# A change to a kernel

A Trainium2 kernel in Tile for eight cores. Each change is traced through the code before it is run; then its result is given, and at the end why.

## The inputs

From the reference program:

~~~python
D_MODEL = 1024
BATCH = 1
SEQ = 512
DEPTH = 2
N_ATT_HEADS = 8
HEAD_DIM = 64
ATT_W = N_ATT_HEADS * HEAD_DIM
N_IDX_HEADS = 4
IDX_DIM = HEAD_DIM
INDEX_TOPK_MAX = 256
Q_BLOCK = 128
D_SSM = D_MODEL
SSM_HEAD_DIM = 64
N_SSM_HEADS = D_SSM // SSM_HEAD_DIM
N_GROUPS = 2
D_STATE = 128
CONV_K = 4
CHUNK = 128
CONV_CH = D_SSM + 2 * N_GROUPS * D_STATE
ROPE_THETA = 10000.0
EPS = 1e-6
NEG = -1e30
IN_SIZES = (ATT_W, HEAD_DIM, HEAD_DIM, ATT_W,
            N_IDX_HEADS * IDX_DIM, IDX_DIM, N_IDX_HEADS,
            D_SSM, CONV_CH, N_SSM_HEADS,
            D_MODEL, D_MODEL)
N_IN = sum(IN_SIZES)
kernel_name = 'hybrid_dsa_ssd_gated_merge_adaln'
_drawn_inputs = setup_float32
def setup_float32(seed: int = 0) -> dict:
    key = jax.random.key(0)
    ks = jax.random.split(key, 16)
    f32 = jnp.float32
    x = jax.random.normal(ks[0], (BATCH, SEQ, D_MODEL), f32)
    c = jax.random.normal(ks[1], (BATCH, D_MODEL), f32)
    w_ada = jax.random.normal(ks[2], (DEPTH, D_MODEL, 3 * D_MODEL), f32) * (0.5 * D_MODEL ** -0.5)
    b_ada = jax.random.normal(ks[3], (DEPTH, 3 * D_MODEL), f32) * 0.02
    norm_g = 1.0 + 0.05 * jax.random.normal(ks[4], (DEPTH, D_MODEL), f32)
    w_in = jax.random.normal(ks[5], (DEPTH, D_MODEL, N_IN), f32) * D_MODEL ** -0.5
    conv_w = jax.random.normal(ks[6], (DEPTH, CONV_K, CONV_CH), f32) * CONV_K ** -0.5
    conv_b = jax.random.normal(ks[7], (DEPTH, CONV_CH), f32) * 0.02
    dt0 = jnp.exp(jax.random.uniform(ks[8], (DEPTH, N_SSM_HEADS), f32, math.log(1e-3), math.log(1e-1)))
    dt_bias = dt0 + jnp.log(-jnp.expm1(-dt0))
    a_log = jnp.log(jax.random.uniform(ks[9], (DEPTH, N_SSM_HEADS), f32, 1.0, 16.0))
    d_skip = 1.0 + 0.1 * jax.random.normal(ks[10], (DEPTH, N_SSM_HEADS), f32)
    ssm_norm_g = 1.0 + 0.05 * jax.random.normal(ks[11], (DEPTH, D_SSM), f32)
    w_branch_a = jax.random.normal(ks[12], (DEPTH, ATT_W, D_MODEL), f32) * ATT_W ** -0.5
    w_branch_s = jax.random.normal(ks[13], (DEPTH, D_SSM, D_MODEL), f32) * D_SSM ** -0.5
    w_out = jax.random.normal(ks[14], (DEPTH, D_MODEL, D_MODEL), f32) * D_MODEL ** -0.5
    final_g = 1.0 + 0.05 * jax.random.normal(ks[15], (D_MODEL,), f32)
    return {'x': x, 'c': c, 'w_ada': w_ada, 'b_ada': b_ada, 'norm_g': norm_g, 'w_in': w_in,
            'conv_w': conv_w, 'conv_b': conv_b, 'dt_bias': dt_bias, 'a_log': a_log, 'd_skip': d_skip,
            'ssm_norm_g': ssm_norm_g, 'w_branch_a': w_branch_a, 'w_branch_s': w_branch_s,
            'w_out': w_out, 'final_g': final_g}
def setup_float32(seed=0):
    import zlib
    import numpy as np
    out = dict(_drawn_inputs(seed))
    spreads = {}
    factors = {'b_ada': 2.943, 'norm_g': 3.164, 'conv_b': 8.0, 'd_skip': 3.542, 'ssm_norm_g': 4.864}
    for name, (base, spread) in spreads.items():
        noise = np.random.default_rng([zlib.crc32(name.encode()), seed]).standard_normal(out[name].shape)
        drawn = base * np.exp(spread * noise) if base else spread * noise
        out[name] = __import__('jax').numpy.asarray(drawn.astype(out[name].dtype))
    for name, factor in factors.items():
        out[name] = (out[name] * factor).astype(out[name].dtype)
    return out
def setup_inputs():
    return {k: jnp.asarray(v).astype(jnp.bfloat16) for k, v in setup_float32(0).items()}
~~~

## The kernel

This version passes the check below.

~~~python
import numpy as np
import ml_dtypes
from concourse import mybir, bass
A = mybir.AluOpType
F = mybir.ActivationFunctionType
AX = mybir.AxisListType
BF = mybir.dt.bfloat16
F32 = mybir.dt.float32
F32R = mybir.dt.float32r
G8 = [list(range(8))]
def input_shard_spec():
    s = ("core_a", "core_b", "hbm")
    return {"x": (None, s, None), "w_ada": (None, None, s)}
def _tables():
    L, hd = 512, 64
    inv = 10000.0 ** (-np.arange(0, hd, 2, dtype=np.float32) / hd)
    ang = np.arange(L, dtype=np.float32)[:, None] * inv.astype(np.float32)[None, :]
    ang = np.concatenate([ang, ang], -1)
    cos, sin = np.cos(ang), np.sin(ang)
    sgn = np.concatenate([-np.ones(32), np.ones(32)]).astype(np.float32)
    rope = np.stack([cos, sin * sgn[None]], 1).astype(np.float32)
    ropeT = np.stack([cos.T, (sin * sgn[None]).T], 1)
    causal = np.where(np.arange(L)[None] <= np.arange(L)[:, None], -1e-30 * np.arange(L)[None], -1e30).astype(np.float32)
    k = np.arange(128)
    c = np.zeros((128, 5, 128), np.float32)
    c[:, 0] = np.eye(128)
    c[:, 1] = k[:, None] > k[None]
    c[:, 2] = k[:, None] <= k[None]
    c[:, 3] = np.where((k[:, None] % 64) == (k[None] % 64), -1e30, 0.0)
    c[:, 4] = np.where(k[:, None] > k[None], -1e30, 0.0)
    return rope, ropeT.astype(np.float32), causal, c
def kernel(tc, ins, outs):
    nc = tc.nc
    V, S, T, P, SY = nc.vector, nc.scalar, nc.tensor, nc.gpsimd, nc.sync
    rope_np, ropeT_np, causal_np, cst_np = _tables()
    rope_d = nc.inline_tensor(rope_np, "rope_tab")
    ropeT_d = nc.inline_tensor(ropeT_np, "ropeT_tab")
    causal_d = nc.inline_tensor(causal_np, "causal_tab")
    cst_d = nc.inline_tensor(cst_np.astype(ml_dtypes.bfloat16), "cst_tab")
    idf_d = nc.inline_tensor(np.eye(128, dtype=np.float32), "idf_tab")
    out = outs[0]
    pid = SY.partition_id()
    grpA = nc.scalar.partition_id() // 4
    w_in, conv_w, conv_b = ins["w_in"], ins["conv_w"], ins["conv_b"]
    from contextlib import ExitStack
    with ExitStack() as es:
        cp = es.enter_context(tc.sbuf_pool(name="const", bufs=1))
        wp = es.enter_context(tc.sbuf_pool(name="w", bufs=1))
        ap = es.enter_context(tc.sbuf_pool(name="act", bufs=1))
        pc = es.enter_context(tc.psum_pool(name="pc", bufs=4))
        pss = es.enter_context(tc.psum_pool(name="ps", bufs=4))
        def cps(name):
            return pc.tile([128, 512], F32, name=name, tag="c")
        def sps(name):
            return pss.tile([128, 512], F32, name=name, tag="s")
        def exchange(stream, *items):
            with tc.collective(replica_groups=G8, shared_outs=[d for d, *_ in items], sems=len(items), stream=stream) as cc:
                for i, (d, s_, kind, pat) in enumerate(items):
                    cc.remote_dma_broadcast_einops(d, s_, remote_sem=cc.sems[i], **{kind: pat})
                for i, (d, *_) in enumerate(items):
                    cc.wait_inc(cc.sems[i], 16, acquire=[d])
        AG = ("repeat", "R p f -> S p R f")
        A2A = ("rearrange", "R p (S f) -> S p R f")
        def load(dst, src, step):
            for k in range(0, dst.shape[1], step):
                SY.dma_start(out=dst[:, k:k + step], in_=src[:, k:k + step])
        def kp(src):
            return src.rearrange("(k p) n -> p k n", p=128)
        stg = cp.tile([72, 128], BF, name="stg")
        stb = cp.tile([48, 128], BF, name="stb")
        brow = cp.tile([1, 2, 3, 128], BF, name="brow")
        cst = cp.tile([128, 5, 128], BF, name="cst")
        SY.dma_start(out=stg[0:8, :], in_=ins["c"].rearrange("o (k p) -> (o k) p", p=128))
        SY.dma_start(out=cst[:, 0], in_=cst_d[:, 0, :])
        wada = [wp.tile([128, 8, 384], BF, name=f"wada{l}", tag="wada", bufs=1) for l in range(2)]
        load(wada[0], kp(ins["w_ada"][0]), 4)
        xr = ap.tile([64, 1024], BF, name="xr", tag="fc", bufs=5)
        S.dma_start(out=xr[:], in_=ins["x"][0])
        identf_t = cp.tile([128, 128], F32, name="identf")
        S.dma_start(out=identf_t[:], in_=idf_d[:, :])
        S.dma_start(out=stg[8:24, :], in_=ins["norm_g"].rearrange("l (k p) -> (l k) p", p=128))
        S.dma_start(out=stg[24:72, :], in_=ins["b_ada"].rearrange("l (k p) -> (l k) p", p=128))
        S.dma_start(out=cst[:, 1:5], in_=cst_d[:, 1:5, :])
        grp = pid // 4
        offs = [pid * 128, 1024 + grp * 128, 1280 + grp * 128]
        hp = cp.tile([128, 3, 2, 2], BF, name="hp")
        rope = cp.tile([64, 2, 64], F32, name="rope")
        causal = cp.tile([128, 256], F32, name="causal")
        ropeT = cp.tile([64, 2, 512], F32, name="ropeT")
        W = [{}, {}]
        def load_loc(l):
            w = W[l]
            wl = kp(w_in[l])
            w["loc"] = wp.tile([128, 8, 468], BF, name="wloc", tag="wloc", bufs=1)
            load(w["loc"][:, :, 0:324], wl[:, :, 1152:1476], 4)
            load(w["loc"][:, :, 324:452], wl[:, :, 512:640], 8)
            load(w["loc"][:, :, 452:468], wl[:, :, 4036:4052], 8)
        def load_bc(l):
            W[l]["bc"] = wp.tile([128, 8, 512], BF, name="wbc", tag="wbc", bufs=1)
            load(W[l]["bc"], kp(w_in[l])[:, :, 3524:4036], 4)
        def load_col(l, a, b):
            if a == 0:
                W[l]["col"] = wp.tile([128, 8, 640], BF, name="wcol", tag="wcol", bufs=1)
            for c0, o, n in [(0, 2500 + pid * 128, 128), (128, 1476 + pid * 128, 128), (256, pid * 64, 64), (320, 640 + pid * 64, 64),
                             (384, 4052 + pid * 128, 128), (512, 5076 + pid * 128, 128)][a:b]:
                load(W[l]["col"][:, :, c0:c0 + n], kp(w_in[l])[:, :, bass.ds(o, n)], 8 if l == 0 else 4)
        def load_out(l, nm):
            src = {"s": "w_branch_s", "a": "w_branch_a", "o": "w_out"}[nm]
            sv = kp(ins[src][l])
            t = wp.tile([128, sv.shape[1], 1024], BF, name="w" + nm, tag="wa" if nm == "a" else "wso", bufs=1)
            W[l][nm] = t
            for k in range(sv.shape[1]):
                for hf in range(2):
                    SY.dma_start(out=t[:, k, hf * 512:hf * 512 + 512], in_=sv[:, k, hf * 512:hf * 512 + 512])
        load_loc(0)
        SY.dma_start(out=rope[:], in_=rope_d[bass.ds(pid * 64, 64), :, :])
        gscr = cp.tile([1, 8], F32, name="gscr")
        gscb = cp.tile([1, 8], BF, name="gscb")
        def gate_on(apx):
            SY.dma_start(out=gscr[0:1, 0:1] if apx.dtype == F32 else gscb[0:1, 0:2], in_=apx)
        identf = identf_t[:]
        identb = cst[:, 0, :]
        u1b, t2b, negdup = cst[:, 1, :], cst[:, 2, :], cst[:, 3, :]
        onesf_t = cp.tile([128, 128], F32, name="onesf")
        P.memset(onesf_t[:], 1.0)
        onesf = onesf_t[:]
        maskz = cp.tile([128, 2, 256], BF, name="maskz")
        P.memset(maskz[:], 0.0)
        onesb = cp.tile([1, 512], BF, name="onesb")
        V.memset(onesb[:], 1.0)
        def trans(dst_ps, src, ident):
            T.transpose(dst_ps, src, ident)
        xT_ps = pc.tile([128, 8, 64], BF, name="xT_ps", tag="c")
        for k in range(8):
            trans(xT_ps[:, k], xr[:, k * 128:(k + 1) * 128], identb[0:64, 0:64])
        xT = ap.tile([128, 8, 64], F32, name="xT", tag="xT", bufs=2)
        V.tensor_copy(xT[:], xT_ps[:])
        sqr = ap.tile([64, 1024], BF, name="sqr", tag="fc", bufs=5)
        ssq0 = cp.tile([64, 1], F32, name="ssq0")
        S.activation(sqr[:], xr[:], F.Square, accum_out=ssq0[:])
        pT = pc.tile([128, 128], BF, name="pT", tag="c")
        trans(pT[:, 0:8], stg[0:8, :], identb[0:8, 0:8])
        cT = cp.tile([128, 8], F32, name="cT")
        V.tensor_copy(cT[:], pT[:, 0:8])
        th = cp.tile([128, 8], F32, name="th")
        S.activation(th[:], cT[:], F.Tanh, scale=0.5)
        sc = cp.tile([128, 8], F32, name="sc")
        V.tensor_scalar(th[:], th[:], 1.0, 0.5, A.add, A.mult)
        V.tensor_tensor(sc[:], th[:], cT[:], A.mult)
        schl = cp.tile([128, 8, 2], BF, name="schl")
        V.tensor_copy(schl[:, :, 0], sc[:])
        V.tensor_tensor(schl[:, :, 1], sc[:], schl[:, :, 0], A.subtract)
        moda = []
        def modulation(l):
            mps = pss.tile([128, 6], F32, name="mps", tag="s")
            for m in range(3):
                for k in range(8):
                    T.matmul(mps[:, m * 2:m * 2 + 2], lhsT=wada[l][:, k, m * 128:(m + 1) * 128], rhs=schl[:, k, :], start=(k == 0), stop=(k == 7))
            modl = cp.tile([128, 3], F32, name=f"modl{l}")
            V.tensor_reduce(modl[:], mps[:].rearrange("p (a b) -> p a b", b=2), axis=AX.X, op=A.add)
            ma = cp.tile([128, 8, 3], F32, name=f"moda{l}")
            exchange("m", (ma[:], modl[:], *AG))
            moda.append(ma)
        modulation(0)
        gate_on(moda[0][0:1, 0, 0:1])
        load_bc(0)
        prT_ps = pc.tile([128, 72], BF, name="prT_ps", tag="c")
        trans(prT_ps[:], stg[:], identb[0:72, 0:72])
        prT = cp.tile([128, 72], F32, name="prT")
        V.tensor_copy(prT[:], prT_ps[:])
        mod = cp.tile([128, 2, 24], F32, name="mod")
        A1 = cp.tile([128, 2, 8], F32, name="A1")
        gate = cp.tile([128, 2, 8], F32, name="gate")
        def mod_finish(l):
            V.tensor_tensor(mod[:, l].rearrange("p (r m) -> p r m", m=3), moda[l][:],
                            prT[:, 24 + 24 * l:48 + 24 * l].rearrange("p (r m) -> p r m", m=3), A.add)
            V.scalar_tensor_tensor(A1[:, l], mod[:, l, 8:16], 1.0, prT[:, 8 + 8 * l:16 + 8 * l], A.add, A.mult)
            V.tensor_scalar(gate[:, l], mod[:, l, 16:24], 0.5, None, A.mult)
        def late_params():
            ps_ = pc.tile([128, 48], BF, name="prB_ps", tag="c")
            trans(ps_[:], stb[:], identb[0:48, 0:48])
            V.tensor_copy(prB[:], ps_[:])
            V.tensor_copy(hpf[:], hp[:])
            S.activation(hpf[:, 1], hpf[:, 1], F.Exp)
            V.tensor_scalar(hpf[:, 1], hpf[:, 1], -1.0, None, A.mult)
            V.tensor_copy(Dc[0:64, :], hpf[0:64, 2, :, 0])
            V.tensor_copy(Dc[64:128, :], hpf[64:128, 2, :, 1])
            V.tensor_scalar(browh[:], brow[:], 0.5, None, A.mult)
        prB = cp.tile([128, 48], F32, name="prB")
        hpf = cp.tile([128, 3, 2, 2], F32, name="hpf")
        Dc = cp.tile([128, 2], F32, name="Dc")
        browh = cp.tile([1, 2, 3, 128], BF, name="browh")
        mhalf = cp.tile([128, 1], F32, name="mhalf")
        V.memset(mhalf[:], -0.5)
        def rs_bcast(ms_of, n, width, name):
            ms = ap.tile([64, width], F32, name=name + "ms", tag="ms")
            V.tensor_scalar(ms[:], ms_of, 1.0 / n, 1e-6, A.mult, A.add)
            rs = ap.tile([64, width], F32, name=name + "rs", tag="rs")
            P.tensor_tensor(rs[:], ms[:], mhalf[0:64, :].to_broadcast([64, width]), A.pow)
            return rs
        def bcast_rows(rs, width, name):
            rb = cps(name + "rb")
            for j in range(width):
                T.matmul(rb[:, j * 64:(j + 1) * 64], lhsT=rs[:, j:j + 1].to_broadcast([64, 128]), rhs=identf[0:64, 0:64], start=True, stop=True)
            return rb
        def colsum(sq, groups, name):
            rd = ap.tile([128, groups, 64], F32, name=name + "rd", tag="rd")
            V.tensor_reduce(rd[:], sq[:].rearrange("p (g k) f -> p g f k", g=groups), axis=AX.X, op=A.add)
            ssp = cps(name + "ss")
            for j in range(groups):
                T.matmul(ssp[0:64, j:j + 1], lhsT=rd[:, j], rhs=onesf[:, 0:1], start=True, stop=True)
            return ssp[0:64, 0:groups]
        def bc(apx):
            return apx.unsqueeze(2).to_broadcast([128, apx.shape[1], 64])
        def xnorm(xT, name):
            sq = ap.tile([128, 8, 64], F32, name="sq", tag="fc", bufs=5)
            S.activation(sq[:], xT[:], F.Square)
            return rs_bcast(colsum(sq, 1, name), 1024, 1, name)
        def split_hl(src, dst):
            V.tensor_copy(dst[:, 0], src)
            V.tensor_tensor(dst[:, 1], src, dst[:, 0], A.subtract)
        def projT(ps_tile, wt, c0, ncol, kk, rhs, np_):
            for c in range(ncol):
                n = 0
                for ps in range(np_):
                    for k in range(kk):
                        T.matmul(ps_tile[:, c * 64:(c + 1) * 64], lhsT=wt[:, k, c0 + c * 128:c0 + (c + 1) * 128], rhs=rhs[:, ps, k], start=(n == 0), stop=(n == np_ * kk - 1))
                        n += 1
        for l in range(2):
            hp_prec = l == 0
            AD = F32 if hp_prec else BF
            SD = F32R if hp_prec else BF
            npass = 2 if hp_prec else 1
            w = W[l]
            rs = rs_bcast(ssq0[:], 1024, 1, "n0") if l == 0 else xnorm(xT, "n1")
            if l == 0:
                rb = bcast_rows(rs, 1, "n0")
                xh = ap.tile([128, 8, 64], F32, name="xh", tag="fc", bufs=5)
                V.tensor_tensor(xh[:], xT[:], rb[:, 0:64].unsqueeze(1).to_broadcast([128, 8, 64]), A.mult)
                mod_finish(0)
            else:
                rb = bcast_rows(rs, 1, "n1")
                xh = ap.tile([128, 8, 64], F32, name="xh", tag="fc", bufs=5)
                V.tensor_tensor(xh[:], xT[:], rb[:, 0:64].unsqueeze(1).to_broadcast([128, 8, 64]), A.mult)
            h = ap.tile([128, 8, 64], F32, name="h", tag="fc", bufs=5)
            hl = ap.tile([128, 2, 8, 64], BF, name="hl", tag="hl")
            for e, a, b in ((V, 0, 4), (P, 4, 6)):
                e.tensor_tensor(h[:, a:b], xh[:, a:b], bc(A1[:, l, a:b]), A.mult)
                e.tensor_tensor(h[:, a:b], h[:, a:b], bc(mod[:, l, a:b]), A.add)
            for k in (6, 7):
                S.activation(h[:, k], xh[:, k], F.Identity, bias=mod[:, l, k:k + 1], scale=A1[:, l, k:k + 1])
            V.tensor_copy(hl[:, 0, 0:4], h[:, 0:4])
            S.activation(hl[:, 0, 4:8], h[:, 4:8], F.Copy)
            V.tensor_tensor(hl[:, 1], h[:], hl[:, 0], A.subtract)
            hall = [ap.tile([128, 8, 8, 64], BF, name=f"hall{i}", tag=f"hall{i}") for i in range(npass)]
            exchange("h", *[(hall[i][:].rearrange("p r k f -> p r (k f)"), hl[:, i].rearrange("p k f -> p (k f)"), *AG) for i in range(npass)])
            if l == 0:
                gate_on(hall[1][0:1, 0, 0, 0:2])
                load_col(0, 0, 2)
                for i in range(3):
                    SY.dma_start(out=stb[24 + i * 8:32 + i * 8, :], in_=conv_w.rearrange("l t c -> (l t) c")[:, bass.ds(offs[i], 128)])
                    SY.dma_start(out=brow[0:1, :, i, :], in_=conv_b[:, bass.ds(offs[i], 128)].unsqueeze(0))
                for i, n in enumerate(("dt_bias", "a_log", "d_skip")):
                    SY.dma_start(out=hp[:, i], in_=ins[n][:, bass.ds(pid * 2, 2)].unsqueeze(0).to_broadcast([128, 2, 2]))
                SY.dma_start(out=stb[0:16, :], in_=ins["ssm_norm_g"].rearrange("l (k p) -> (l k) p", p=128))
                SY.dma_start(out=stb[16:24, :], in_=ins["final_g"].rearrange("(k p) -> k p", p=128))
                for hf in range(2):
                    SY.dma_start(out=causal[hf * 64:hf * 64 + 64, :], in_=causal_d[bass.ds(pid * 64, 64), hf * 256:hf * 256 + 256])
                SY.dma_start(out=ropeT[:], in_=ropeT_d[:, :, :])
                load_col(0, 2, 6)
            loc = cps("loc")
            for ps in range(2):
                for k in range(8):
                    T.matmul(loc[0:64, 0:468], lhsT=hl[:, ps, k], rhs=w["loc"][:, k], start=(ps + k == 0), stop=(ps + k == 8))
            bcp = sps("bcp")
            projT(bcp, w["bc"], 0, 4, 8, hl, npass)
            def rope_rows(dst, src, nh, tag):
                s3 = src.rearrange("p (h d) -> p h d", d=64)
                B = ap.tile([64, nh, 64], F32, name="ropeB", tag=tag)
                V.tensor_tensor(dst, s3, rope[:, 0:1, :].to_broadcast([64, nh, 64]), A.mult)
                V.tensor_tensor(B[:, :, 0:32], s3[:, :, 32:64], rope[:, 1:2, 0:32].to_broadcast([64, nh, 32]), A.mult)
                V.tensor_tensor(B[:, :, 32:64], s3[:, :, 0:32], rope[:, 1:2, 32:64].to_broadcast([64, nh, 32]), A.mult)
                V.tensor_tensor(dst, dst, B[:], A.add)
            qk = ap.tile([64, 6, 64], F32, name="qk", tag="qk")
            rope_rows(qk[:, 0:5], loc[0:64, 0:320], 5, "ropeB5")
            V.tensor_copy(qk[:, 5], qk[:, 4])
            wi = ap.tile([128, 4], F32, name="wi", tag="wi")
            dtl = ap.tile([128, 16], F32, name="dtl", tag="dtl")
            for hf in range(2):
                V.tensor_scalar(wi[hf * 64:hf * 64 + 64], loc[0:64, 320:324], 0.0625, None, A.mult)
                V.tensor_copy(dtl[hf * 64:hf * 64 + 64], loc[0:64, 452:468])
            tp = cps("tp")
            trans(tp[:, 0:64], qk[:, 4:6].rearrange("p a b -> p (a b)"), identf[0:64, 0:64])
            trans(tp[:, 64:128], qk[:, 0:2].rearrange("p a b -> p (a b)"), identf[0:64, 0:64])
            trans(tp[:, 128:192], qk[:, 2:4].rearrange("p a b -> p (a b)"), identf[0:64, 0:64])
            kiT = ap.tile([128, 64], F32, name="kiT", tag="kiT")
            V.tensor_copy(kiT[:], tp[:, 0:64])
            qiT = ap.tile([128, 2, 64], F32, name="qiT", tag="qiT")
            V.tensor_copy(qiT[:].rearrange("p a b -> p (a b)"), tp[:, 64:192])
            kia = ap.tile([128, 8, 64], F32, name="kia", tag="kia")
            dta = ap.tile([128, 8, 2], F32, name="dta", tag="dta")
            exchange("ki", (kia[:], kiT[:], *AG), (dta[:], dtl[:], *A2A))
            kr = ap.tile([64, 2, 64], F32, name="kr", tag="kr")
            rope_rows(kr[:, 0:1], loc[0:64, 324:388], 1, "ropeB1")
            V.tensor_copy(kr[:, 1], kr[:, 0])
            vd = ap.tile([128, 64], AD, name="vd", tag="vd")
            for hf in range(2):
                V.tensor_copy(vd[hf * 64:hf * 64 + 64, :], loc[0:64, 388:452])
            idl = identf if hp_prec else identb
            kvp = pss.tile([128, 64], F32, name="kvp", tag="s")
            trans(kvp[:], kr[:].rearrange("p a b -> p (a b)"), identf[0:64, 0:64])
            khl = ap.tile([128, 2, 64], BF, name="khl", tag="khl")
            split_hl(kvp[:], khl[:])
            kall = [ap.tile([128, 8, 64], BF, name=f"kall{i}", tag=f"kall{i}") for i in range(npass)]
            va = ap.tile([128, 8, 64], AD, name="va", tag="va")
            exchange("kv", *[(kall[i][:], khl[:, i], *AG) for i in range(npass)], (va[:], vd[:], *AG))
            bcl = ap.tile([128, 256], AD, name="bcl", tag="bcl")
            S.activation(bcl[:], bcp[:, 0:256], F.Copy)
            bca = ap.tile([128, 8, 256], AD, name="bca", tag="big")
            exchange("bc", (bca[:], bcl[:], *AG))
            if l == 0:
                late_params()
                gate_on(kall[0][0:1, 0, 0:2])
                load(wada[1], kp(ins["w_ada"][1]), 2)
                load_out(0, "s")
                load_out(0, "a")
            vv = ap.tile([128, 4, 64], AD, name="vv", tag="vv")
            for hf in range(2):
                P.tensor_copy(vv[hf * 64:hf * 64 + 64], va[hf * 64:hf * 64 + 64].rearrange("p (t e) f -> p t e f", e=2)[:, :, hf])
            def cstart(i, name):
                pp = sps(name)
                for k in range(8):
                    T.matmul(pp[:], lhsT=w["col"][:, k, i * 128:(i + 1) * 128], rhs=hall[0][:, :, k, :], start=(k == 0), stop=(k == 7 and npass == 1))
                return pp
            def cend(pp, i):
                if npass == 2:
                    for k in range(8):
                        T.matmul(pp[:], lhsT=w["col"][:, k, i * 128:(i + 1) * 128], rhs=hall[1][:, :, k, :], start=False, stop=(k == 7))
            def cproj(i, name):
                pp = cstart(i, name)
                cend(pp, i)
                return pp
            def conv(i, src, odt):
                xp = ap.tile([128, 515], SD, name=f"xp{i}", tag="xp", bufs=2)
                P.memset(xp[:, 0:3].bitcast(F32) if hp_prec else xp[:, 0:3], 0.0)
                S.activation(xp[:, 3:515] if i == 0 else xp[:, 3:515].rearrange("p (r f) -> p r f", f=64), src, F.Copy)
                dg = ap.tile([128, 4, 128], SD, name="dg", tag="dg", bufs=2)
                col = 24 + i * 8 + l * 4
                for t in range(4):
                    P.tensor_scalar(dg[:, t], identf, prB[:, col + t:col + t + 1], 0.5, A.mult, A.mult)
                cv = sps(f"cv{i}")
                for t in range(4):
                    T.matmul(cv[:], lhsT=dg[:, t], rhs=xp[:, t:t + 512], start=(t == 0), stop=False)
                T.matmul(cv[:], lhsT=browh[0:1, l, i], rhs=onesb[0:1, :], start=False, stop=True)
                tt = ap.tile([128, 512], F32, name="tt", tag="fs", bufs=4)
                S.activation(tt[:], cv[:], F.Tanh)
                o = ap.tile([128, 512], odt, name=f"cvo{i}", tag=f"cvo{i}")
                V.scalar_tensor_tensor(o[:], tt[:], 1.0, cv[:], A.add, A.mult)
                return o
            xsp = cstart(0, "xsp")
            zp = cstart(1, "zp")
            dots = [cps(f"dot{b}") for b in range(2)]
            for j in range(2):
                for b in range(2):
                    for hf in range(2):
                        T.matmul(dots[b][hf * 64:hf * 64 + 64, j * 256:j * 256 + 256], lhsT=qiT[b * 64:b * 64 + 64, j, :],
                                 rhs=kia[b * 64:b * 64 + 64, hf * 4:hf * 4 + 4].rearrange("p r f -> p (r f)"), start=True, stop=True)
            rl = []
            for b in range(2):
                r = ap.tile([128, 2, 256], F32, name="relu", tag="relu", bufs=2)
                S.activation(r[:].rearrange("p j f -> p (j f)"), dots[b][:], F.Relu)
                rl.append(r)
            score = None
            for hh in range(4):
                ns = ap.tile([128, 256], F32, name="score", tag="score", bufs=2)
                V.scalar_tensor_tensor(ns[:], rl[hh % 2][:, hh // 2], wi[:, hh:hh + 1], causal[:] if score is None else score[:], A.mult, A.add)
                score = ns
            ml = ap.tile([128, 128], F32, name="ml", tag="ml")
            cur = score
            for i in range(16):
                V.max(ml[:, i * 8:i * 8 + 8], cur[:])
                if i < 15:
                    nx = ap.tile([128, 256], F32, name="work", tag="work", bufs=2)
                    V.match_replace(nx[:], ml[:, i * 8:i * 8 + 8], cur[:], -3e38)
                    cur = nx
            mlB = ap.tile([64, 128], F32, name="mlB", tag="mlB")
            V.tensor_copy(mlB[:], ml[64:128, ::-1])
            V.tensor_tensor(mlB[:], mlB[:], ml[0:64, :], A.max)
            Tm = ap.tile([64, 1], F32, name="Tm", tag="Tm")
            V.tensor_reduce(Tm[:], mlB[:], axis=AX.X, op=A.min)
            Td = ap.tile([128, 1], F32, name="Td", tag="Td")
            for hf in range(2):
                V.tensor_scalar(Td[hf * 64:hf * 64 + 64], Tm[:], -1e29, None, A.max)
            for hf in range(2):
                V.tensor_scalar(maskz[hf * 64:hf * 64 + 64, hf], score[hf * 64:hf * 64 + 64], Td[hf * 64:hf * 64 + 64], None, A.is_lt)
            dx = ap.tile([128, 4, 2], F32, name="dx", tag="dx")
            for hf in range(2):
                hs = slice(hf * 64, hf * 64 + 64)
                V.tensor_tensor(dx[hs], dta[hs].rearrange("p (c e) h -> p c e h", e=2)[:, :, hf], hpf[hs, 0, l].unsqueeze(1).to_broadcast([64, 4, 2]), A.add)
            da = ap.tile([128, 4, 2], F32, name="da", tag="da")
            S.activation(da[:], dx[:], F.Abs)
            S.activation(da[:], da[:], F.Exp, scale=-1.0)
            S.activation(da[:], da[:], F.Ln, bias=1.0)
            dt = ap.tile([128, 4, 2], F32, name="dt", tag="dt")
            V.scalar_tensor_tensor(dt[:], dx[:], 0.0, da[:], A.max, A.add)
            adt = ap.tile([128, 4, 2], F32, name="adt", tag="adt")
            V.tensor_tensor(adt[:], dt[:], hpf[:, 1, l].unsqueeze(1).to_broadcast([128, 4, 2]), A.mult)
            ahl = ap.tile([128, 2, 4, 2], BF, name="ahl", tag="ahl")
            split_hl(adt[:], ahl[:])
            nap = cps("nap")
            for i in range(2):
                T.matmul(nap[:, 0:8], lhsT=t2b, rhs=ahl[:, i].rearrange("p c h -> p (c h)"), start=(i == 0), stop=(i == 1))
            nacs = ap.tile([128, 4, 2], F32, name="nacs", tag="nacs")
            V.tensor_scalar(nacs[:].rearrange("p c h -> p (c h)"), nap[:, 0:8], -1.0, None, A.mult)
            E = []
            for hh in range(2):
                sg = cps("sg")
                e = ap.tile([128, 4, 128], F32, name="E", tag="ex", bufs=4)
                for c in range(4):
                    sl = slice(c * 128, c * 128 + 128)
                    for i in range(2):
                        T.matmul(sg[:, sl], lhsT=ahl[:, i, c, hh:hh + 1].to_broadcast([128, 128]), rhs=t2b, start=(i == 0), stop=False)
                    T.matmul(sg[:, sl], lhsT=identb, rhs=cst[:, 4, :], start=False, stop=True)
                    S.activation(e[:, c], sg[:, sl], F.Exp, bias=nacs[:, c, hh:hh + 1])
                E.append(e)
            ac = cps("ac")
            for hh in range(2):
                for c in range(4):
                    for i in range(2):
                        T.matmul(ac[hh * 64:hh * 64 + 64, c * 128:c * 128 + 128], lhsT=ahl[:, i, c, hh:hh + 1].to_broadcast([128, 64]), rhs=t2b, start=(i == 0), stop=(i == 1))
            X = ap.tile([128, 512], F32, name="X", tag="ex", bufs=4)
            S.activation(X[:], ac[:], F.Exp)
            cdp = cps("cdp")
            T.matmul(cdp[:, 0:8], lhsT=onesf, rhs=adt[:].rearrange("p c h -> p (c h)"), start=True, stop=True)
            cd = ap.tile([128, 4, 2], F32, name="cd", tag="cd")
            S.activation(cd[:].rearrange("p c h -> p (c h)"), cdp[:, 0:8], F.Exp)
            cend(xsp, 0)
            xs = conv(0, xsp[:], F32)
            Bt = conv(1, bca[:, :, bass.ds(grpA * 64, 64)], SD)
            Ct = conv(2, bca[:, :, bass.ds(grpA * 64 + 128, 64)], SD)
            cend(zp, 1)
            tt = ap.tile([128, 512], F32, name="tt", tag="fs", bufs=4)
            S.activation(tt[:], zp[:], F.Tanh, scale=0.5)
            zc = ap.tile([128, 512], F32, name="zc", tag="fs", bufs=4)
            S.activation(zc[:], zp[:], F.Copy)
            sz = ap.tile([128, 512], F32, name="sz", tag="sz")
            P.tensor_tensor(sz[:], tt[:], zc[:], A.mult)
            P.tensor_tensor(sz[:], sz[:], zc[:], A.add)
            cb = sps("cb")
            for c in range(4):
                sl = slice(c * 128, c * 128 + 128)
                T.matmul(cb[:, sl], lhsT=Bt[:, sl], rhs=Ct[:, sl], start=True, stop=True)
            cbs = ap.tile([128, 512], F32, name="cbs", tag="fs", bufs=4)
            S.activation(cbs[:], cb[:], F.Copy)
            M = []
            for hh in range(2):
                m = ap.tile([128, 4, 128], SD, name="M", tag="mr", bufs=4)
                (V, P)[hh].tensor_tensor(m[:].rearrange("p c l -> p (c l)"), (cb, cbs)[hh][:], E[hh][:].rearrange("p c l -> p (c l)"), A.mult)
                M.append(m)
            xtp = sps("xtp")
            for c in range(4):
                trans(xtp[:, c * 128:c * 128 + 128], xs[:, c * 128:c * 128 + 128], identf)
            xdz = ap.tile([128, 4, 2, 128], SD, name="xdz", tag="xdz")
            P.memset(xdz[:].bitcast(F32) if hp_prec else xdz[:], 0.0)
            xd2 = ap.tile([128, 4, 128], BF, name="xd2", tag="xd2")
            x4 = xtp[:].rearrange("p (c h d) -> p c h d", c=4, h=2)
            for hh in range(2):
                xv = xdz[:, :, hh, hh * 64:hh * 64 + 64]
                V.tensor_tensor(xv, x4[:, :, hh], dt[:, :, hh:hh + 1].to_broadcast([128, 4, 64]), A.mult)
                V.tensor_tensor(xd2[:, :, hh * 64:hh * 64 + 64], xv, E[hh][:, :, 127:128].to_broadcast([128, 4, 64]), A.mult)
            BtR = Bt
            btp = pss.tile([128, 512], F32 if hp_prec else BF, name="btp", tag="s")
            for c in range(3):
                if hp_prec:
                    trans(btp[:, c * 128:c * 128 + 128], Bt[:, c * 128:c * 128 + 128].bitcast(F32), identf)
                else:
                    trans(btp[:, c * 128:c * 128 + 128], Bt[:, c * 128:c * 128 + 128], identb)
            bk = ap.tile([128, 3, 128], BF, name="bk", tag="bk")
            S.activation(bk[:].rearrange("p c n -> p (c n)"), btp[:, 0:384], F.Copy)
            stp = sps("stp")
            for c in range(3):
                T.matmul(stp[:, c * 128:c * 128 + 128], lhsT=bk[:, c], rhs=xd2[:, c], start=True, stop=True)
            pv = None
            prev = []
            for c in range(3):
                pn = ap.tile([128, 128], SD, name="pv", tag="pv", bufs=3)
                for hh in range(2):
                    hs = slice(hh * 64, hh * 64 + 64)
                    if pv is None:
                        V.tensor_copy(pn[:, hs], stp[:, c * 128 + hh * 64:c * 128 + hh * 64 + 64])
                    else:
                        V.scalar_tensor_tensor(pn[:, hs], pv[:, hs], cd[:, c, hh:hh + 1], stp[:, c * 128 + hh * 64:c * 128 + hh * 64 + 64], A.mult, A.add)
                pv = pn
                prev.append(pn)
            yo = sps("yo")
            for c in range(3):
                sl = slice(c * 128 + 128, c * 128 + 256)
                T.matmul(yo[:, sl], lhsT=prev[c][:], rhs=Ct[:, sl], start=True, stop=True)
            yp = sps("yp")
            for c in range(4):
                sl = slice(c * 128, c * 128 + 128)
                for hh in range(2):
                    T.matmul(yp[:, sl], lhsT=xdz[:, c, hh], rhs=M[hh][:, c], start=(hh == 0), stop=(hh == 1))
            y1 = ap.tile([128, 512], F32, name="y1", tag="fs", bufs=4)
            V.scalar_tensor_tensor(y1[:], xs[:], Dc[:, l:l + 1], yp[:], A.mult, A.add)
            yx = ap.tile([128, 384], F32, name="yx", tag="fs", bufs=4)
            V.tensor_tensor(yx[:], X[:, 128:512], yo[:, 128:512], A.mult)
            V.tensor_tensor(y1[:, 128:512], y1[:, 128:512], yx[:], A.add)
            y2 = ap.tile([128, 512], F32, name="y2", tag="y2")
            V.scalar_tensor_tensor(y2[:], y1[:], 0.5, sz[:], A.mult, A.mult)
            yg = ap.tile([128, 8, 64], F32, name="yg", tag="yg")
            exchange("y", (yg[:], y2[:], *A2A))
            qp = cproj(2, "qp")
            qs = ap.tile([128, 512], BF, name="qs", tag="qs")
            rot = ap.tile([64, 512], F32, name="rot", tag="fs", bufs=4)
            for hf in range(2):
                S.activation(rot[hf * 32:hf * 32 + 32, :], qp[32 - hf * 32:64 - hf * 32, :], F.Copy)
            q1 = ap.tile([64, 512], F32, name="q1", tag="fs", bufs=4)
            V.tensor_tensor(q1[:], qp[0:64, :], ropeT[:, 0, :], A.mult)
            P.tensor_tensor(rot[:], rot[:], ropeT[:, 1, :], A.mult)
            P.tensor_tensor(q1[:], q1[:], rot[:], A.add)
            S.activation(qs[0:64, :], q1[:], F.Copy)
            V.tensor_tensor(qs[64:128, :], q1[:], qs[0:64, :], A.subtract)
            tga = ap.tile([64, 512], F32, name="tga", tag="fs", bufs=4)
            S.activation(tga[:], qp[64:128, :], F.Tanh, scale=0.5)
            gsr = ap.tile([64, 512], AD, name="gsr", tag="mr", bufs=4)
            V.scalar_tensor_tensor(gsr[:], tga[:], 1.0, qp[64:128, :], A.add, A.mult)
            qall = ap.tile([128, 8, 64], BF, name="qall", tag="qall")
            gar = ap.tile([64, 8, 64], AD, name="gar", tag="gar")
            exchange("q", (qall[:], qs[:], *A2A), (gar[:], gsr[:], *A2A))
            sga = ap.tile([128, 4, 64], AD, name="sga", tag="sga")
            for hf in range(2):
                P.tensor_copy(sga[hf * 64:hf * 64 + 64], gar[:].rearrange("p (k e) f -> p k e f", e=2)[:, :, hf])
            glt = []
            for i in range(2):
                gp = cproj(3 + i, f"gp{i}")
                tg = ap.tile([128, 512], AD, name=f"tg{i}", tag="mr", bufs=4)
                S.activation(tg[:], gp[:], F.Tanh, scale=0.5)
                glt.append(tg)
            gts = ap.tile([128, 2, 8, 64], AD, name="gts", tag="big")
            exchange("g", *[(gts[:, i], glt[i][:], *A2A) for i in range(2)])
            if l == 0:
                modulation(1)
                mod_finish(1)
                load_loc(1)
                load_bc(1)
                load_col(1, 0, 6)
                load_out(0, "o")
                for nm in "sao":
                    load_out(1, nm)
            pr = []
            for g in range(4):
                lg = cps(f"lg{g}")
                for i in range(npass):
                    T.matmul(lg[:], lhsT=qall[:, 2 * g:2 * g + 2, :].rearrange("p a b -> p (a b)"), rhs=kall[i][:].rearrange("p r f -> p (r f)"), start=(i == 0), stop=False)
                T.matmul(lg[:], lhsT=negdup, rhs=maskz[:].rearrange("p a b -> p (a b)"), start=False, stop=True)
                mx = ap.tile([128, 1], F32, name="mx", tag="mx", bufs=2)
                V.reduce_max(mx[:], lg[:], axis=AX.X)
                V.tensor_scalar(mx[:], mx[:], -0.125, None, A.mult)
                p = ap.tile([128, 512], AD, name="p", tag="ex", bufs=4)
                sm = ap.tile([128, 1], F32, name="sm", tag="sm", bufs=2)
                S.activation(p[:], lg[:], F.Exp, bias=mx[:], scale=0.125, accum_out=sm[:])
                rc = ap.tile([128, 1], F32, name="rc", tag="rc", bufs=2)
                V.reciprocal(rc[:], sm[:])
                V.tensor_scalar(p[:], p[:], rc[:], None, A.mult)
                pr.append(p)
            ysq = ap.tile([128, 8, 64], F32, name="ysq", tag="fs", bufs=4)
            S.activation(ysq[:], yg[:], F.Square)
            yb = bcast_rows(rs_bcast(colsum(ysq, 2, f"y{l}"), 512, 2, f"y{l}"), 2, f"y{l}")
            yn = ap.tile([128, 8, 64], F32, name="yn", tag="fs", bufs=4)
            V.tensor_tensor(yn[:], yg[:], bc(prB[:, 8 * l:8 + 8 * l]), A.mult)
            for g in range(2):
                V.tensor_tensor(yn[:, g * 4:g * 4 + 4], yn[:, g * 4:g * 4 + 4], yb[:, g * 64:g * 64 + 64].unsqueeze(1).to_broadcast([128, 4, 64]), A.mult)
            ynhl = ap.tile([128, 2, 8, 64], BF, name="ynhl", tag="ynhl")
            split_hl(yn[:], ynhl[:])
            ysp = sps("ysp")
            projT(ysp, w["s"], 0, 8, 8, ynhl, npass)
            m2 = ap.tile([128, 512], F32, name="m2", tag="y2")
            V.scalar_tensor_tensor(m2[:], gts[:, 1].rearrange("p k f -> p (k f)"), 1.0, ysp[:], A.add, A.mult)
            op = pss.tile([128, 256], F32, name="op", tag="s")
            pts = []
            for t in range(4):
                ptp = pc.tile([128, 512], AD, name="ptp", tag="c")
                for g in range(4):
                    trans(ptp[:, g * 128:(g + 1) * 128], pr[g][:, t * 128:(t + 1) * 128], idl)
                pt = ap.tile([128, 512], AD, name="pt", tag="mr", bufs=4)
                if t % 2:
                    S.activation(pt[:], ptp[:], F.Copy)
                else:
                    V.tensor_copy(pt[:], ptp[:])
                pts.append(pt)
            for e in range(2):
                for t in range(4):
                    T.matmul(op[e * 64:e * 64 + 64, :], lhsT=vv[:, t], rhs=pts[t][:].rearrange("p (g e f) -> p g e f", g=4, e=2)[:, :, e, :], start=(t == 0), stop=(t == 3))
            og = ap.tile([128, 4, 64], F32, name="og", tag="og")
            V.scalar_tensor_tensor(og[:].rearrange("p j f -> p (j f)"), op[:], 0.5, sga[:].rearrange("p j f -> p (j f)"), A.mult, A.mult)
            oghl = ap.tile([128, 2, 4, 64], BF, name="oghl", tag="oghl")
            split_hl(og[:], oghl[:])
            yap = cps("yap")
            projT(yap, w["a"], 0, 8, 4, oghl, npass)
            mg = ap.tile([128, 8, 64], F32, name="mg", tag="fc", bufs=5)
            mgf = mg[:].rearrange("p k f -> p (k f)")
            V.scalar_tensor_tensor(mgf, gts[:, 0].rearrange("p k f -> p (k f)"), 1.0, yap[:], A.add, A.mult)
            V.tensor_tensor(mgf, mgf, m2[:], A.add)
            mghl = ap.tile([128, 2, 8, 64], BF, name="mghl", tag="mghl")
            split_hl(mg[:], mghl[:])
            xop = cps("xop")
            projT(xop, w["o"], 0, 8, 8, mghl, npass)
            xt = ap.tile([128, 8, 64], F32, name="xt", tag="fc", bufs=5)
            V.tensor_tensor(xt[:], xop[:].rearrange("p (k f) -> p k f", k=8), bc(gate[:, l]), A.mult)
            xn = ap.tile([128, 8, 64], F32, name="xT", tag="xT", bufs=2)
            V.tensor_tensor(xn[:], xt[:], xT[:], A.add)
            xT = xn
        rsf = xnorm(xT, "fin")
        fh = ap.tile([128, 8, 64], F32, name="fh", tag="fc", bufs=5)
        V.tensor_tensor(fh[:], xT[:], bc(prB[:, 16:24]), A.mult)
        orow = ap.tile([64, 1024], BF, name="orow", tag="relu", bufs=2)
        for half in range(2):
            fp = cps("fp")
            for k in range(4):
                trans(fp[0:64, k * 128:(k + 1) * 128], fh[:, half * 4 + k], identf)
            if half:
                S.activation(orow[:, half * 512:(half + 1) * 512], fp[0:64, :], F.Copy, scale=rsf[:])
            else:
                V.tensor_scalar(orow[:, half * 512:(half + 1) * 512], fp[0:64, :], rsf[:], None, A.mult)
        oall = ap.tile([64, 8, 1024], BF, name="oall", tag="hall0")
        exchange("h", (oall[:], orow[:], *AG))
        SY.dma_start(out=out[0].rearrange("(r p) f -> p r f", p=64), in_=oall[:])
~~~

## The check

Each version is built for the chip and then run in the instruction-level simulator with its race detector on. The run must end, and the outputs must be finite and agree with the reference within bounds. A version can fail by a data race, a semaphore race, a deadlock, NaN or inf, wrong values, a read of memory that it has not written, or a refusal by the build. The simulator fills memory that was never written with NaN and refuses most reads of bytes that still belong to an earlier tile. Tile gives a tile its slot at its first write; tiles of one tag take their slots in the order in which the code first writes them, while other ready work may be reordered; a deadlock over slots is found when the kernel is built. The race detector takes semaphore waits and drains, with what follows from them, as order. Queue order serves between TensorE's matmuls and transposes, except in the row-tile case below; on another engine it does not order a compute instruction's write after an earlier compute instruction's read, whatever the distance. It also counts as data races, when nothing orders them, two engines on one PSUM bank and 32-partition quadrant, reads included; two matmuls from different row tiles of one tiling mode into one bank and quadrant; and two Pool instructions in which different Q7 cores both read or both write the same 16 partitions, the cores being counted from each operand's start partition. A wait on an engine's compute instruction covers its earlier compute instructions. Most reads of SBUF or PSUM bytes last written under another tensor's name are refused, padding included.

## Change 1, to the kernel above

~~~diff
--- before.py
+++ after.py
@@ -49,6 +49,7 @@
         ap = es.enter_context(tc.sbuf_pool(name="act", bufs=1))
         pc = es.enter_context(tc.psum_pool(name="pc", bufs=4))
         pss = es.enter_context(tc.psum_pool(name="ps", bufs=4))
+        es.enter_context(tc.manual_schedule(engines={mybir.EngineType.SP}))
         def cps(name):
             return pc.tile([128, 512], F32, name=name, tag="c")
         def sps(name):
@@ -104,6 +105,10 @@
             for c0, o, n in [(0, 2500 + pid * 128, 128), (128, 1476 + pid * 128, 128), (256, pid * 64, 64), (320, 640 + pid * 64, 64),
                              (384, 4052 + pid * 128, 128), (512, 5076 + pid * 128, 128)][a:b]:
                 load(W[l]["col"][:, :, c0:c0 + n], kp(w_in[l])[:, :, bass.ds(o, n)], 8 if l == 0 else 4)
+        gscr = cp.tile([1, 8], F32, name="gscr")
+        gscb = cp.tile([1, 8], BF, name="gscb")
+        def gate_on(apx):
+            SY.dma_start(out=gscr[0:1, 0:1] if apx.dtype == F32 else gscb[0:1, 0:2], in_=apx)
         def load_out(l, nm):
             src = {"s": "w_branch_s", "a": "w_branch_a", "o": "w_out"}[nm]
             sv = kp(ins[src][l])
@@ -112,12 +117,10 @@
             for k in range(sv.shape[1]):
                 for hf in range(2):
                     SY.dma_start(out=t[:, k, hf * 512:hf * 512 + 512], in_=sv[:, k, hf * 512:hf * 512 + 512])
+                if k % 2 == 1:
+                    gate_on(t[0:1, k - 1, 0:2])
         load_loc(0)
         SY.dma_start(out=rope[:], in_=rope_d[bass.ds(pid * 64, 64), :, :])
-        gscr = cp.tile([1, 8], F32, name="gscr")
-        gscb = cp.tile([1, 8], BF, name="gscb")
-        def gate_on(apx):
-            SY.dma_start(out=gscr[0:1, 0:1] if apx.dtype == F32 else gscb[0:1, 0:2], in_=apx)
         identf = identf_t[:]
         identb = cst[:, 0, :]
         u1b, t2b, negdup = cst[:, 1, :], cst[:, 2, :], cst[:, 3, :]
@@ -294,33 +297,37 @@
             trans(tp[:, 64:128], qk[:, 0:2].rearrange("p a b -> p (a b)"), identf[0:64, 0:64])
             trans(tp[:, 128:192], qk[:, 2:4].rearrange("p a b -> p (a b)"), identf[0:64, 0:64])
             kiT = ap.tile([128, 64], F32, name="kiT", tag="kiT")
-            V.tensor_copy(kiT[:], tp[:, 0:64])
+            ki_ins = V.tensor_copy(kiT[:], tp[:, 0:64])
             qiT = ap.tile([128, 2, 64], F32, name="qiT", tag="qiT")
             V.tensor_copy(qiT[:].rearrange("p a b -> p (a b)"), tp[:, 64:192])
             kia = ap.tile([128, 8, 64], F32, name="kia", tag="kia")
             dta = ap.tile([128, 8, 2], F32, name="dta", tag="dta")
-            exchange("ki", (kia[:], kiT[:], *AG), (dta[:], dtl[:], *A2A))
             kr = ap.tile([64, 2, 64], F32, name="kr", tag="kr")
             rope_rows(kr[:, 0:1], loc[0:64, 324:388], 1, "ropeB1")
             V.tensor_copy(kr[:, 1], kr[:, 0])
-            vd = ap.tile([128, 64], AD, name="vd", tag="vd")
+            kvs = ap.tile([128, 128], AD, name="kvs", tag="kvs")
+            vd = kvs[:, 64:128]
+            kvf = kvs[:].bitcast(BF) if hp_prec else kvs[:]
             for hf in range(2):
                 V.tensor_copy(vd[hf * 64:hf * 64 + 64, :], loc[0:64, 388:452])
             idl = identf if hp_prec else identb
-            kvp = pss.tile([128, 64], F32, name="kvp", tag="s")
-            trans(kvp[:], kr[:].rearrange("p a b -> p (a b)"), identf[0:64, 0:64])
-            khl = ap.tile([128, 2, 64], BF, name="khl", tag="khl")
-            split_hl(kvp[:], khl[:])
-            kall = [ap.tile([128, 8, 64], BF, name=f"kall{i}", tag=f"kall{i}") for i in range(npass)]
-            va = ap.tile([128, 8, 64], AD, name="va", tag="va")
-            exchange("kv", *[(kall[i][:], khl[:, i], *AG) for i in range(npass)], (va[:], vd[:], *AG))
+            kvp = cps("kvp")[:, 0:64]
+            trans(kvp, kr[:].rearrange("p a b -> p (a b)"), identf[0:64, 0:64])
+            V.tensor_copy(kvf[:, 0:64], kvp)
+            if hp_prec:
+                V.tensor_tensor(kvf[:, 64:128], kvp, kvf[:, 0:64], A.subtract)
+            kva = ap.tile([128, 8, 128], AD, name="kva", tag="kva")
+            kab = kva[:].bitcast(BF) if hp_prec else kva[:]
+            kall = [kab[:, :, i * 64:i * 64 + 64] for i in range(npass)]
+            va = kva[:, :, 64:128]
             bcl = ap.tile([128, 256], AD, name="bcl", tag="bcl")
             S.activation(bcl[:], bcp[:, 0:256], F.Copy)
             bca = ap.tile([128, 8, 256], AD, name="bca", tag="big")
-            exchange("bc", (bca[:], bcl[:], *AG))
+            exchange("ki", (kia[:], kiT[:], *AG), (dta[:], dtl[:], *A2A), (kva[:], kvs[:], *AG), (bca[:], bcl[:], *AG))
             if l == 0:
-                late_params()
-                gate_on(kall[0][0:1, 0, 0:2])
+                with tc.issue_after(ki_ins.ins):
+                    late_params()
+                gate_on(kva[0:1, 0, 0:1])
                 load(wada[1], kp(ins["w_ada"][1]), 2)
                 load_out(0, "s")
                 load_out(0, "a")
@@ -516,11 +523,12 @@
             for hf in range(2):
                 S.activation(rot[hf * 32:hf * 32 + 32, :], qp[32 - hf * 32:64 - hf * 32, :], F.Copy)
             q1 = ap.tile([64, 512], F32, name="q1", tag="fs", bufs=4)
-            V.tensor_tensor(q1[:], qp[0:64, :], ropeT[:, 0, :], A.mult)
+            S.activation(q1[:], qp[0:64, :], F.Copy)
             P.tensor_tensor(rot[:], rot[:], ropeT[:, 1, :], A.mult)
+            P.tensor_tensor(q1[:], q1[:], ropeT[:, 0, :], A.mult)
             P.tensor_tensor(q1[:], q1[:], rot[:], A.add)
             S.activation(qs[0:64, :], q1[:], F.Copy)
-            V.tensor_tensor(qs[64:128, :], q1[:], qs[0:64, :], A.subtract)
+            P.tensor_tensor(qs[64:128, :], q1[:], qs[0:64, :], A.subtract)
             tga = ap.tile([64, 512], F32, name="tga", tag="fs", bufs=4)
             S.activation(tga[:], qp[64:128, :], F.Tanh, scale=0.5)
             gsr = ap.tile([64, 512], AD, name="gsr", tag="mr", bufs=4)
@@ -552,7 +560,7 @@
             for g in range(4):
                 lg = cps(f"lg{g}")
                 for i in range(npass):
-                    T.matmul(lg[:], lhsT=qall[:, 2 * g:2 * g + 2, :].rearrange("p a b -> p (a b)"), rhs=kall[i][:].rearrange("p r f -> p (r f)"), start=(i == 0), stop=False)
+                    T.matmul(lg[:], lhsT=qall[:, 2 * g:2 * g + 2, :].rearrange("p a b -> p (a b)"), rhs=kall[i], start=(i == 0), stop=False)
                 T.matmul(lg[:], lhsT=negdup, rhs=maskz[:].rearrange("p a b -> p (a b)"), start=False, stop=True)
                 mx = ap.tile([128, 1], F32, name="mx", tag="mx", bufs=2)
                 V.reduce_max(mx[:], lg[:], axis=AX.X)
~~~

### Trace

1. The hunks, in diff order.
   - `manual_schedule` on SP: the sync queue follows code order.
   - `gscr`, `gscb` and `gate_on` move up. `load_out` gains a gate after every odd `k`.
   - `V.tensor_copy(kiT...)` is named `ki_ins`. The "ki", "kv" and "bc" exchanges become one with four items.
   - `vd`, `khl`, `kall` and `va` become views of `kvs` and `kva`. `kvp` moves from tag "s" to tag "c".
   - `late_params` goes under `issue_after`, and the gate reads `kva`.
   - `q1` is filled by ScalarE, and its multiply and the low half of `qs` go to Pool.
   - The logits take `rhs=kall[i]` without the rearrange.

2. Does the moved gate scratch have a reader before a writer? `gscr` and `gscb` are only destinations of `gate_on`, never sources, and the closure is defined before `load_out` is called. Shapes: `t[0:1, k - 1, 0:2]` is BF, two elements into `gscb[0:1, 0:2]`. `kva[0:1, 0, 0:1]` in layer 0 is F32, one element into `gscr[0:1, 0:1]`. Both fit. Repeated writes of one scratch are write-after-write, which Tile orders by semaphore. Row `k-1` is written by the two `hf` DMAs just before, and the gate's read covers the first of them.

3. Can SP in code order block itself? The queue is, after the loads of `c` into `stg[0:8, :]` and of `cst[:, 0]`: `wada[0]`, `load_loc(0)`, `rope`, gate on `moda[0]`, `load_bc(0)`, gate on `hall[1]`, `load_col(0,..)` with the parameter loads, gate on `kva`, `wada[1]`, s and a of layer 0, then the layer 1 loads, "o" of layer 0, and s, a, o of layer 1.
   - Gate on `moda[0]` needs `wada[0]` and `c`, both earlier.
   - Gate on `hall[1]` needs `x` (scalar queue) and `moda[0]`; nothing later on SP.
   - Gate on `kva` needs the merged exchange, hence `w["loc"]`, `rope` and `w["bc"]`, all earlier on SP.

4. Weight slots, one per tag. `load_out(0, "o")` (tag wso) waits for `projT(ysp, w["s"]...)` of layer 0, fed by `col` and `s`, both earlier. `load_out(1, "s")` waits for `xop`, which needs "o" of layer 0, just before it. `load_out(1, "a")` waits for `yap`. `load_out(1, "o")` waits for `ysp` of layer 1, whose weights `loc`, `bc`, `col` and `s` are all earlier. The added gates wait only on rows already issued, and the only later `SY.dma_start` is the output. One open point: if the collective issued its remote DMAs or ready signals from SP, layer 1's exchanges would stand behind `load_out(1, "o")` and a cycle would form. The printed code does not show the issuing engine; the Trainium skill does not say which engine sends these. No printed line puts them on SP.

5. Bytes of the packed tile, layer 0. `kvs` is F32 `[128, 128]`, 512 bytes. The BF view is 256 wide: the high half at bytes 0 to 127, the low half at 128 to 255, and `vd = kvs[:, 64:128]` at bytes 256 to 511. No overlap, and all are written before the exchange: `kvf[:, 0:64]`, `kvf[:, 64:128]`, and two 64-row copies. In layer 1 `kvs` is BF: key in 0 to 63, value in 64 to 127, also full.

6. Reads of `kva`. Layer 0: each rank has 128 F32, 256 BF in the view, so `kab[:, :, 0:64]` and `kab[:, :, 64:128]` are high and low, and `kva[:, :, 64:128]` is the value. Layer 1: `npass` is 1 and only 0 to 63 is taken as key. The rhs is `[128, 8, 64]`, 512 columns into `lg[:]`; `hall[0][:, :, k, :]` feeds the 512-wide `pp[:]` in the same form. Does a bitcast that changes element size scale the last dimension? The kernel only shows F32R to F32, so that definition is unseen; the slices are consistent with scaling. The same tensor stands behind both views. The exchange copies F32 words that hold BF pairs without casting, as both ends are AD.

7. `va` is now a slice rather than a tile: `va[hf * 64:hf * 64 + 64].rearrange("p (t e) f -> p t e f", e=2)` splits only the rank dimension, which a stride permits. Space: removed are 256 + 256 + 2048 + 2048 bytes (`khl`, `vd`, two `kall`, `va`), added 512 + 4096; 4608 both ways.

8. PSUM order for tag "c", four slots: `n0rb`, `loc`, `tp`, `kvp`, then `prB_ps`, which takes the slot freed once `xh` has read `rb`. `dot0` can follow `tp` or `loc`; the last readers of `loc` are the `kr` rope products and the `vd` copies, and none waits for a dot. `prB_ps` waits for `stb`, loaded before the `kva` gate, so that gate cannot hold it up. For tag "s", `mps`, `bcp`, `xsp`, `zp` fill four and `cv0` takes a freed one. The PE transpose of `kvp` is F32 in and out.

9. Does `issue_after` make a cycle? It ties the VectorE instructions of `late_params` behind `ki_ins`, traced earlier, which needs only `tp`. The transpose and the `Exp` get no such edge. No return path.

10. Merged exchange: `bca` shares tag "big" with `gts`. In layer 1 its slot needs layer 0's `gts` reads done, by `m2` and `mg`; `xT` of layer 1 already comes after both. Four semaphores, one per item, each with its own 16 and acquire: no wait counts another item's increments.

11. Pool changes. ScalarE reads `qp` from PSUM, and Pool touches only `q1`, `rot`, `ropeT` and `qs` in SBUF, as is required: the Trainium skill bars GpSimd from PSUM. The subtraction reads partitions 0 to 63 and writes 64 to 127; counted from operand starts, cores 0 to 3 serve both. Does another Pool instruction, on whatever tensor, write partitions 64 to 127 with other cores? Yes: `sz`, for one, is written from partition 0 over all 128, so cores 4 to 7 serve 64 to 127; such a pair has to be ordered, and the kernel leaves that to Tile. `q1` is used from partition 0 by every Pool instruction, so each core meets its own bytes. The high half comes from ScalarE and is waited on by Tile. `rot`, `q1`, `tga` keep their first-write order in tag "fs"; `tga` can follow `y1`, freed by `y2`. Values are the same F32 product, sum and difference.

12. Weighing: no certain fault appears. The riskiest new access is `load_out(1, "o")` on an SP in code order; it closes because `load_out(1, "s")` and every other layer 1 weight stand before it. The remaining doubts are the unseen issuing engine of the collectives and the resizing bitcast. The forecast is a pass, with deadlock as the likeliest alternative.

Verdict before the run: it passes the check (chance of passing: 79 in 100).

### Result

The version passed the check.

## Why change 1 passed

A near version produced NaN or inf:

~~~text
concourse.bass_interp.WorkerFailure: Worker process crashed during simulation: 1 (exit code 1), 2 (exit code 1), 3 (exit code 1), 4 (exit code 1), 5 (exit code 1), 6 (exit code 1), 7 (exit code 1), 8 (exit code 1)
Worker 1 raised bass_rust.NonfiniteError: kvs_391 has 26 nan elements, 0.079345703125%
(The other workers' errors are in this exception's `raised`, and on stderr.)
~~~

From that version to this one:

~~~diff
--- before.py
+++ after.py
@@ -306,7 +306,7 @@
             rope_rows(kr[:, 0:1], loc[0:64, 324:388], 1, "ropeB1")
             V.tensor_copy(kr[:, 1], kr[:, 0])
-            kvs = ap.tile([128, 2, 128] if hp_prec else [128, 2, 64], BF, name="kvs", tag="kvs")
-            kvf = kvs[:].rearrange("p a b -> p (a b)")
-            vd = kvf[:, 128:256].bitcast(F32) if hp_prec else kvf[:, 64:128]
+            kvs = ap.tile([128, 128], AD, name="kvs", tag="kvs")
+            vd = kvs[:, 64:128]
+            kvf = kvs[:].bitcast(BF) if hp_prec else kvs[:]
             for hf in range(2):
                 V.tensor_copy(vd[hf * 64:hf * 64 + 64, :], loc[0:64, 388:452])
@@ -317,16 +317,16 @@
             if hp_prec:
                 V.tensor_tensor(kvf[:, 64:128], kvp, kvf[:, 0:64], A.subtract)
-            nkv = 256 if hp_prec else 128
-            kva = ap.tile([128, 8, nkv], BF, name="kva", tag="kva")
-            kall = [kva[:, :, i * 64:i * 64 + 64] for i in range(npass)]
-            va = kva[:, :, 128:256].bitcast(F32) if hp_prec else kva[:, :, 64:128]
+            kva = ap.tile([128, 8, 128], AD, name="kva", tag="kva")
+            kab = kva[:].bitcast(BF) if hp_prec else kva[:]
+            kall = [kab[:, :, i * 64:i * 64 + 64] for i in range(npass)]
+            va = kva[:, :, 64:128]
             bcl = ap.tile([128, 256], AD, name="bcl", tag="bcl")
             S.activation(bcl[:], bcp[:, 0:256], F.Copy)
             bca = ap.tile([128, 8, 256], AD, name="bca", tag="big")
-            exchange("ki", (kia[:], kiT[:], *AG), (dta[:], dtl[:], *A2A), (kva[:], kvf, *AG), (bca[:], bcl[:], *AG))
+            exchange("ki", (kia[:], kiT[:], *AG), (dta[:], dtl[:], *A2A), (kva[:], kvs[:], *AG), (bca[:], bcl[:], *AG))
             if l == 0:
                 with tc.issue_after(ki_ins.ins):
                     late_params()
-                gate_on(kva[0:1, 0, 0:2])
+                gate_on(kva[0:1, 0, 0:1])
                 load(wada[1], kp(ins["w_ada"][1]), 2)
                 load_out(0, "s")
~~~

The place most likely to break was the packed buffer `kvs`, where F32 values and BF key halves share 512 bytes per partition in layer 0. What keeps it sound is `kvs = ap.tile([128, 128], AD, name="kvs", tag="kvs")`: the tile has the values' own dtype, only the key writes go through `kvf = kvs[:].bitcast(BF)`, and the exchange sends `kvs[:]` in the tile's own dtype.

The near version declared the tile BF and wrote values through `kvf[:, 128:256].bitcast(F32)`. The message says `kvs_391 has 26 nan elements, 0.079345703125%`. 26 of 128 × 256 = 32768 elements is exactly that share, so the tile was judged as BF elements. An F32 word split in two puts arbitrary mantissa bits in its lower half; with the eight exponent bits all ones and a nonzero fraction that half reads as NaN, though the F32 value is finite. `vd` is written twice, for both `hf`, which suits an even count.

In the passing tile the keys are seen as F32 words. Each word's exponent comes from the upper BF of a pair; that BF is finite, so the word is finite.

What the message shows is that finiteness was judged on BF elements over the whole buffer. That dtype is the one of the view that the exchange reads, not of the tile's declaration as such: BF in the near version (`kvf`) and F32 in the passing one (`kvs[:]`), where the view takes no bitcast. The near version's bytes are the same and its exchange casts nothing; no run of it on a chip is shown.

The trace in hindsight. The forecast was right. Steps 5 and 6 decided it for layout: the halves do not overlap and "without casting, as both ends are AD" holds. They did not ask how the packed bits read in the dtype of the view that the exchange reads, which is the risk the near version met, so the reasons close it only in part.

Step 2 is false in one detail: "Row `k-1` is written by the two `hf` DMAs just before". The two just before the gate write row `k`; row `k-1` is written by the pair before those. The conclusion stands.

The pass settles, in the checker, the doubt in step 4 over SP and the collectives and the one in step 6 over the resizing bitcast. Both rested on unprinted behaviour.

To carry over. When tensors of two dtypes are packed into one buffer by bitcast, check how every word reads in the dtype of each view through which it is read, which is the tile's declared dtype where the read takes no bitcast: F32 values read through a BF view can read as NaN in their lower halves, while finite BF pairs read through an F32 view stay finite.
